# A change to a kernel

A Trainium2 kernel in Tile for eight cores. Each change is traced through the code before it is run; then its result is given, and at the end why.

## The inputs

From the reference program:

~~~python
D_MODEL = 1024
BATCH = 1
SEQ = 1024
DEPTH = 1
HEAD_DIM = 64
N_ATTN_HEADS = 8
ATTN_WIDTH = N_ATTN_HEADS * HEAD_DIM
LRU_WIDTH = D_MODEL - ATTN_WIDTH
N_LRU_BLOCKS = 8
LRU_BLOCK = LRU_WIDTH // N_LRU_BLOCKS
MIX_WIDTH = ATTN_WIDTH + LRU_WIDTH
IN_WIDTH = 3 * ATTN_WIDTH + 2 * LRU_WIDTH
CONV_WIDTH = 4
LRU_C = 8.0
D_FF = 4 * D_MODEL
BLOCK_Q = 128
EPS = 1e-6
kernel_name = 'hymba_style_rglru_stickbreaking_block'
_drawn_inputs = setup_float32
def setup_float32(seed: int = 0) -> dict:
    key = jax.random.key(0)
    ks = jax.random.split(key, 17)
    f32 = jnp.float32
    nrm = lambda kk, shape, s: jax.random.normal(kk, shape, f32) * s
    a0 = jax.random.uniform(ks[10], (DEPTH, LRU_WIDTH), f32, minval=0.9, maxval=0.999)
    return {
        'x': jax.random.normal(ks[0], (BATCH, SEQ, D_MODEL), f32),
        'norm1_g': 1.0 + nrm(ks[1], (DEPTH, D_MODEL), 0.02),
        'w_in': nrm(ks[2], (DEPTH, D_MODEL, IN_WIDTH), D_MODEL ** -0.5),
        'conv_w': nrm(ks[3], (DEPTH, CONV_WIDTH, LRU_WIDTH), CONV_WIDTH ** -0.5),
        'conv_b': nrm(ks[4], (DEPTH, LRU_WIDTH), 0.01),
        'w_rg': nrm(ks[5], (DEPTH, N_LRU_BLOCKS, LRU_BLOCK, LRU_BLOCK), LRU_BLOCK ** -0.5),
        'b_rg': nrm(ks[6], (DEPTH, LRU_WIDTH), 0.01),
        'w_ig': nrm(ks[7], (DEPTH, N_LRU_BLOCKS, LRU_BLOCK, LRU_BLOCK), LRU_BLOCK ** -0.5),
        'b_ig': nrm(ks[8], (DEPTH, LRU_WIDTH), 0.01),
        'lru_lambda': jnp.log(a0) - jnp.log1p(-a0),
        'q_norm_g': 1.0 + nrm(ks[11], (DEPTH, HEAD_DIM), 0.02),
        'k_norm_g': 1.0 + nrm(ks[12], (DEPTH, HEAD_DIM), 0.02),
        'w_out': nrm(ks[13], (DEPTH, MIX_WIDTH, D_MODEL), MIX_WIDTH ** -0.5),
        'norm2_g': 1.0 + nrm(ks[14], (DEPTH, D_MODEL), 0.02),
        'w_up': nrm(ks[15], (DEPTH, D_MODEL, D_FF), D_MODEL ** -0.5),
        'w_down': nrm(ks[16], (DEPTH, D_FF, D_MODEL), D_FF ** -0.5),
    }
def setup_float32(seed=0):
    import zlib
    import numpy as np
    out = dict(_drawn_inputs(seed))
    spreads = {}
    factors = {'norm1_g': 4.154,
     'conv_b': 5.414,
     'b_rg': 33.672,
     'b_ig': 31.594,
     'q_norm_g': 8.0,
     'k_norm_g': 8.0,
     'norm2_g': 9.248}
    for name, (base, spread) in spreads.items():
        noise = np.random.default_rng([zlib.crc32(name.encode()), seed]).standard_normal(out[name].shape)
        drawn = base * np.exp(spread * noise) if base else spread * noise
        out[name] = __import__('jax').numpy.asarray(drawn.astype(out[name].dtype))
    for name, factor in factors.items():
        out[name] = (out[name] * factor).astype(out[name].dtype)
    return out
def setup_inputs():
    return {k: jnp.asarray(v).astype(jnp.bfloat16) for k, v in setup_float32(0).items()}
~~~

## The kernel

This version passes the check below. Lines that stand in the diff are not repeated here, as marked.

~~~python
from contextlib import ExitStack
import concourse.bass as bass
import concourse.tile as tile
from concourse import mybir
F32 = mybir.dt.float32
BF16 = mybir.dt.bfloat16
ALU = mybir.AluOpType
ACT = mybir.ActivationFunctionType
AX = mybir.AxisListType
_N_CORES = 8
EPS = 1e-6
ALL = ("core_a", "core_b", "hbm")
def input_shard_spec():
    return {
        "conv_w": (None, None, ALL),
        "conv_b": (None, ALL),
        "b_rg": (None, ALL),
        "b_ig": (None, ALL),
        "lru_lambda": (None, ALL),
        "w_rg": (None, ALL, None, None),
        "w_ig": (None, ALL, None, None),
        "w_up": (None, None, "hbm"),
        "w_down": (None, "hbm", None),
    }
def rev(ap):
    a = [list(d) for d in ap.ap]
    step, num = a[-1]
    a[-1] = [-step, num]
    return bass.AP(tensor=ap.tensor, offset=ap.offset + step * (num - 1), ap=a)
def kernel(tc, ins, outs):
    nc = tc.nc
    out = outs[0][0]
    x = ins["x"][0]
    w_in = ins["w_in"][0]
    w_out = ins["w_out"][0]
    w_up = ins["w_up"][0]
    w_down = ins["w_down"][0]
    V, S, G, T, Y = nc.vector, nc.scalar, nc.gpsimd, nc.tensor, nc.sync
    with ExitStack() as es:
        cst = es.enter_context(tc.sbuf_pool(name="cst", bufs=1))
        l1 = es.enter_context(tc.sbuf_pool(name="l1", bufs=1))
        wk = es.enter_context(tc.sbuf_pool(name="wk", bufs=2))
# ... lines 43 to 79 stand in the diff
        lnb = cst.tile([128, 1], F32, name="lnb")
        V.memset(lnb[:], 1e-18)
        Ib = []
        for b in range(2):
# ... lines 84 to 99 stand in the diff
        dg = cst.tile([128, 128], BF16, name="dg")
        V.tensor_scalar(out=dg[:], in0=ident[:], scalar1=ss[:, 3:4], scalar2=None, op0=ALU.mult)
        hown = l1.tile([128, 2, 8, 64], BF16, tag="h2", name="hown")
# ... lines 103 to 178 stand in the diff
            V.tensor_reduce(out=st[:, 0, :], in_=sq[:].rearrange("p a (j b) -> p (a j) b", j=2), axis=AX.X, op=ALU.add)
# ... lines 180 to 185 stand in the diff
            for a in range(2):
# ... lines 187 to 196 stand in the diff
                z = ps.tile([128, 512], F32, tag="z", name=f"z{i}_{k0}")
                last = k0 + m == n
                T.matmul(z[:, 0:m], lhsT=qT[:, i * 128:(i + 1) * 128], rhs=kT[:, k0:k0 + m], start=True, stop=not last)
# ... lines 200 to 326 stand in the diff
~~~

## The check

Each version is built for the chip and then run in the instruction-level simulator with its race detector on. The run must end, and the outputs must be finite and agree with the reference within bounds. A version can fail by a data race, a semaphore race, a deadlock, NaN or inf, wrong values, a read of memory that it has not written, or a refusal by the build. The simulator fills memory that was never written with NaN and refuses most reads of bytes that still belong to an earlier tile. Tile gives a tile its slot at its first write; tiles of one tag take their slots in the order in which the code first writes them, while other ready work may be reordered; a deadlock over slots is found when the kernel is built.

## Change 1, to the kernel above

~~~diff
--- before.py
+++ after.py
@@ -43,37 +43,21 @@
         sm = es.enter_context(tc.sbuf_pool(name="sm", bufs=2))
         ps = es.enter_context(tc.psum_pool(name="ps", bufs=2))
         pid_y = Y.partition_id()
-        pid_s = S.partition_id()
-        xown = l1.tile([128, 1024], BF16, tag="x2b", name="xown")
-        for c in range(2):
-            Y.dma_start(out=xown[c * 64:(c + 1) * 64, :], in_=x[bass.ds(pid_y * 64 + c * 512, 64), :])
-        win = cst.tile([128, 8, 5, 64], BF16, name="win")
-        w_in_v = w_in.rearrange("(k p) c -> p k c", p=128)
-        for j in (3, 4, 0, 1, 2):
-            S.dma_start(out=win[:, :, j, :], in_=w_in_v[:, :, bass.ds(pid_s * 64 + j * 512, 64)])
-        prow = cst.tile([26, 128], BF16, name="prow")
-        Y.dma_start(out=prow[0:8, :], in_=ins["norm1_g"][0].rearrange("(r c) -> r c", c=128))
-        def dup(ap):
-            r = ap.shape[0]
-            return ap.unsqueeze(1).to_broadcast([r, 2, 64])
-        def prd(a, b):
-            return prow[a:b, :].rearrange("r (h c) -> r h c", h=2)
-        Y.dma_start(out=prd(16, 20), in_=dup(ins["conv_w"][0]))
-        for r, nm in ((20, "conv_b"), (21, "b_rg"), (22, "b_ig"), (23, "lru_lambda"), (24, "q_norm_g"), (25, "k_norm_g")):
-            Y.dma_start(out=prd(r, r + 1), in_=dup(ins[nm][:, :]))
-        Y.dma_start(out=prow[8:16, :], in_=ins["norm2_g"][0].rearrange("(r c) -> r c", c=128))
-        wrg = cst.tile([128, 128], BF16, name="wrg")
-        wig = cst.tile([128, 128], BF16, name="wig")
-        V.memset(wrg[:], 0.0)
-        V.memset(wig[:], 0.0)
-        for t, nm in ((wrg, "w_rg"), (wig, "w_ig")):
-            for h in range(2):
-                Y.dma_start(out=t[h * 64:(h + 1) * 64, h * 64:(h + 1) * 64], in_=ins[nm][0, 0])
+        es.enter_context(tc.manual_schedule())
+        S.preload_act_table_set("sigmoid_and_others")
+        hT = [cst.tile([128, 8, 8, 64], BF16, name=f"hT{c}") for c in range(2)]
+        mixr = [cst.tile([128, 8, 128], BF16, name=f"mixr{c}") for c in range(2)]
+        res = [[hT[c][:].rearrange("p r k t -> p r (k t)"), cst.tile([128, 8, 512], BF16, name=f"res{c}")[:]] for c in range(2)]
+        shared = [t[:] for t in hT + mixr] + [res[0][1], res[1][1]]
+        cc = es.enter_context(tc.collective(replica_groups=[list(range(8))], shared_outs=shared, sems=8))
+        sems = list(cc.sems)
+        wz = l1.tile([128, 512], BF16, tag="fin", name="wz")
+        V.memset(wz[:], 0.0)
         ident = cst.tile([128, 128], BF16, name="ident")
         mask = cst.tile([128, 128], BF16, name="mask")
         G.memset(ident[:], 1.0)
+        G.memset(mask[:], 0.0)
         G.affine_select(out=ident[:], in_=ident[:], pattern=[[-1, 128]], compare_op=ALU.is_equal, fill=0.0, base=0, channel_multiplier=1)
-        G.memset(mask[:], 0.0)
         G.affine_select(out=mask[:], in_=mask[:], pattern=[[-1, 128]], compare_op=ALU.is_gt, fill=-1e30, base=0, channel_multiplier=1)
         mhalf = cst.tile([128, 4], F32, name="mhalf")
         V.memset(mhalf[:], -0.5)
@@ -84,16 +68,43 @@
             t = cst.tile([128, 1025], F32, name=f"I{b}")
             V.memset(t[:, 1024:1025], 1.0)
             Ib.append(t)
-        hT = [cst.tile([128, 8, 8, 64], BF16, name=f"hT{c}") for c in range(2)]
-        mixr = [cst.tile([128, 8, 128], BF16, name=f"mixr{c}") for c in range(2)]
-        res = [[hT[c][:].rearrange("p r k t -> p r (k t)"), cst.tile([128, 8, 512], BF16, name=f"res{c}")[:]] for c in range(2)]
-        shared = [t[:] for t in hT + mixr] + [res[0][1], res[1][1]]
-        cc = es.enter_context(tc.collective(replica_groups=[list(range(8))], shared_outs=shared, sems=8))
-        sems = list(cc.sems)
+        X = [cst.tile([128, 259], BF16, name=f"X{c}") for c in range(2)]
+        V.memset(X[0][64:128, 0:3], 0.0)
+        wrg = cst.tile([128, 128], BF16, name="wrg")
+        wig = cst.tile([128, 128], BF16, name="wig")
+        V.memset(wrg[:], 0.0)
+        V.memset(wig[:], 0.0)
+        xown = l1.tile([128, 1024], BF16, tag="x2b", name="xown")
+        for c in range(2):
+            Y.dma_start(out=xown[c * 64:(c + 1) * 64, :], in_=x[bass.ds(pid_y * 64 + c * 512, 64), :])
+        prow1 = cst.tile([8, 128], BF16, name="prow1")
+        Y.dma_start(out=prow1[:], in_=ins["norm1_g"][0].rearrange("(r c) -> r c", c=128))
+        win = cst.tile([128, 8, 5, 64], BF16, name="win")
+        w_in_v = w_in.rearrange("(k p) c -> p k c", p=128)
+        for j in (3, 4, 0, 1, 2):
+            Y.dma_start(out=win[:, :, j, :], in_=w_in_v[:, :, bass.ds(pid_y * 64 + j * 512, 64)])
+        def dup(ap):
+            r = ap.shape[0]
+            return ap.unsqueeze(1).to_broadcast([r, 2, 64])
+        prow = cst.tile([18, 128], BF16, name="prow")
+        def prd(a, b):
+            return prow[a:b, :].rearrange("r (h c) -> r h c", h=2)
+        for r, nm in ((12, "conv_b"), (13, "b_rg"), (14, "b_ig"), (15, "lru_lambda"), (16, "q_norm_g"), (17, "k_norm_g")):
+            G.dma_start(out=prd(r, r + 1), in_=dup(ins[nm][:, :]))
+        Y.dma_start(out=prd(8, 12), in_=dup(ins["conv_w"][0]))
+        Y.dma_start(out=prow[0:8, :], in_=ins["norm2_g"][0].rearrange("(r c) -> r c", c=128))
+        for t, nm in ((wrg, "w_rg"), (wig, "w_ig")):
+            for h in range(2):
+                Y.dma_start(out=t[h * 64:(h + 1) * 64, h * 64:(h + 1) * 64], in_=ins[nm][0, 0])
+        def warm(n, nm):
+            t = ps.tile([128, 512], F32, tag="z", name=nm)
+            for _ in range(n):
+                T.matmul(t[:], lhsT=wz[:, 0:128], rhs=wz[:], start=True, stop=True)
+        warm(8, "warm0")
         ss = cst.tile([128, 4], F32, name="ss")
-        jk = cst.tile([128, 1024], BF16, name="jk")
-        S.activation(jk[:, 0:512], xown[:, 0:512], ACT.Square, accum_out=ss[:, 0:1])
-        V.scalar_tensor_tensor(out=jk[:, 512:1024], in0=xown[:, 512:1024], scalar=1.0, in1=xown[:, 512:1024], op0=ALU.mult, op1=ALU.mult, accum_out=ss[:, 1:2])
+        jk = [sm.tile([128, 512], BF16, tag="sq", name=f"jk{b}") for b in range(2)]
+        S.activation(jk[0][:], xown[:, 0:512], ACT.Square, accum_out=ss[:, 0:1])
+        V.scalar_tensor_tensor(out=jk[1][:], in0=xown[:, 512:1024], scalar=1.0, in1=xown[:, 512:1024], op0=ALU.mult, op1=ALU.mult, accum_out=ss[:, 1:2])
         V.tensor_tensor(out=ss[:, 2:3], in0=ss[:, 0:1], in1=ss[:, 1:2], op=ALU.add)
         V.tensor_scalar(out=ss[:, 2:3], in0=ss[:, 2:3], scalar1=1.0 / 1024, scalar2=EPS, op0=ALU.mult, op1=ALU.add)
         G.tensor_tensor(out=ss[:, 3:4], in0=ss[:, 2:3], in1=mhalf[:, 0:1], op=ALU.pow)
@@ -103,76 +114,94 @@
         hps = [ps.tile([128, 4, 2, 64], F32, tag="mm", bufs=3, name=f"hps{b}") for b in range(2)]
         for k in range(8):
             T.matmul(hps[k // 4][:, k % 4].rearrange("p c t -> p (c t)"), lhsT=xown[:, k * 128:(k + 1) * 128], rhs=dg[:], start=True, stop=True)
+        pp1_ps = ps.tile([128, 8], BF16, tag="ms", bufs=1, name="pp1_ps")
+        T.transpose(pp1_ps[:], prow1[:], ident[0:8, 0:8])
+        warm(4, "warm1")
+        pp_ps = ps.tile([128, 18], BF16, tag="ms", bufs=1, name="pp_ps")
+        T.transpose(pp_ps[:], prow[:], ident[0:18, 0:18])
+        warm(8, "warm2")
         for c in range(2):
             V.tensor_copy(out=hown[:, c, 0:4, :], in_=hps[0][:, :, c, :])
             S.copy(hown[:, c, 4:8, :], hps[1][:, :, c, :])
-        for c in range(2):
             inc = cc.remote_dma_broadcast_einops(hT[c][:].rearrange("p r k t -> p r (k t)"), hown[:, c].rearrange("p k t -> p (k t)"), remote_sem=sems[c], repeat="R p f -> S p R f")
             cc.wait_inc(sems[c], inc, acquire=[hT[c][:]])
+        scr = cst.tile([1, 8], BF16, name="scr")
         xo = [cst.tile([128, 1024], BF16, name=f"xo{c}") for c in range(2)]
         wo = cst.tile([128, 8, 1024], BF16, name="wo")
         wu = cst.tile([128, 8, 2048], BF16, name="wu")
         wd = cst.tile([128, 16, 1024], BF16, name="wd")
-        first = hT[0][0:1, 0, 0, 0:1]
-        V.tensor_copy(out=wo[0:1, 0, 0:1], in_=first)
-        V.tensor_copy(out=wo[64:65, 0, 0:1], in_=first)
-        V.tensor_copy(out=wu[0:1, :, 0:1], in_=first.unsqueeze(1).to_broadcast([1, 8, 1]))
-        V.tensor_copy(out=wd[0:1, :, 0:1], in_=first.unsqueeze(1).to_broadcast([1, 16, 1]))
+        def load_wu(n):
+            Y.dma_start(out=wu[:, :, n * 512:(n + 1) * 512], in_=w_up.rearrange("(k p) f -> p k f", p=128)[:, :, n * 512:(n + 1) * 512])
+        def load_wd(hf, q):
+            Y.dma_start(out=wd[:, 8 * q:8 * q + 8, hf * 512:(hf + 1) * 512], in_=w_down.rearrange("(m p) d -> p m d", p=128)[:, 8 * q:8 * q + 8, hf * 512:(hf + 1) * 512])
+        Y.dma_start(out=scr[0:1, 0:1], in_=hT[0][0:1, 0, 0, 0:1])
         for c in range(2):
             Y.dma_start(out=xo[c][:], in_=x[bass.ds((pid_y // 2) * 128 + c * 512, 128), :])
         for h in range(2):
             Y.dma_start(out=wo[h * 64:(h + 1) * 64], in_=w_out[h * 512:(h + 1) * 512, :].rearrange("(k p) d -> p k d", p=64))
-        w_up_v = w_up.rearrange("(k p) f -> p k f", p=128)
-        for k in range(0, 8, 2):
-            Y.dma_start(out=wu[:, k:k + 2, :], in_=w_up_v[:, k:k + 2, :])
-        w_down_v = w_down.rearrange("(m p) d -> p m d", p=128)
-        for m in range(0, 16, 4):
-            Y.dma_start(out=wd[:, m:m + 4], in_=w_down_v[:, m:m + 4])
-        pp_ps = ps.tile([128, 26], BF16, tag="ms", bufs=1, name="pp_ps")
-        T.transpose(pp_ps[:], prow[:], ident[0:26, 0:26])
-        pp = cst.tile([128, 26], F32, name="pp")
+        load_wu(0)
+        def late_weights():
+            Y.dma_start(out=scr[0:1, 1:2], in_=mixr[0][0:1, 0, 0:1])
+            for n in range(1, 4):
+                load_wu(n)
+            for hf in range(2):
+                for q in range(2):
+                    load_wd(hf, q)
+        pp1 = cst.tile([128, 8], F32, name="pp1")
+        V.tensor_copy(out=pp1[:], in_=pp1_ps[:])
+        for k in range(8):
+            V.tensor_scalar(out=win[:, k], in0=win[:, k], scalar1=pp1[:, k:k + 1], scalar2=None, op0=ALU.mult)
+        pp = cst.tile([128, 18], F32, name="pp")
         V.tensor_copy(out=pp[:], in_=pp_ps[:])
-        for k in range(8):
-            V.tensor_scalar(out=win[:, k], in0=win[:, k], scalar1=pp[:, k:k + 1], scalar2=None, op0=ALU.mult)
         gqk = cst.tile([128, 1], F32, name="gqk")
-        V.tensor_tensor(out=gqk[:], in0=pp[:, 24:25], in1=pp[:, 25:26], op=ALU.mult)
+        V.tensor_tensor(out=gqk[:], in0=pp[:, 16:17], in1=pp[:, 17:18], op=ALU.mult)
+        bh = cst.tile([128, 2], F32, name="bh")
+        V.tensor_scalar(out=bh[:], in0=pp[:, 13:15], scalar1=0.5, scalar2=None, op0=ALU.mult)
+        dcv = cst.tile([128, 4, 128], BF16, name="dcv")
+        for k in range(4):
+            V.tensor_scalar(out=dcv[:, k, :], in0=ident[:], scalar1=pp[:, 8 + k:9 + k], scalar2=None, op0=ALU.mult)
         sp2 = cst.tile([128, 1], F32, name="sp2")
-        S.activation(sp2[:], pp[:, 23:24], ACT.Softplus, scale=-1.0)
+        S.activation(sp2[:], pp[:, 15:16], ACT.Softplus, scale=-1.0)
+        S.preload_act_table_set("sigmoid_and_others")
         V.tensor_scalar(out=sp2[:], in0=sp2[:], scalar1=2.0, scalar2=None, op0=ALU.mult)
         nsp4 = cst.tile([128, 1], F32, name="nsp4")
         V.tensor_scalar(out=nsp4[:], in0=sp2[:], scalar1=-2.0, scalar2=None, op0=ALU.mult)
-        bh = cst.tile([128, 2], F32, name="bh")
-        V.tensor_scalar(out=bh[:], in0=pp[:, 21:23], scalar1=0.5, scalar2=None, op0=ALU.mult)
-        dcv = cst.tile([128, 4, 128], BF16, name="dcv")
-        for k in range(4):
-            V.tensor_scalar(out=dcv[:, k, :], in0=ident[:], scalar1=pp[:, 16 + k:17 + k], scalar2=None, op0=ALU.mult)
         vt = cst.tile([128, 8, 64], BF16, name="vt")
         qT = cst.tile([64, 1024], BF16, name="qT")
         kT = cst.tile([64, 1024], BF16, name="kT")
         mix = [cst.tile([128, 4, 2, 128], BF16, name=f"mix{c}") for c in range(2)]
-        X = [cst.tile([128, 259], BF16, name=f"X{c}") for c in range(2)]
-        V.memset(X[0][64:128, 0:3], 0.0)
         gls = [cst.tile([128, 256], BF16, name=f"gl{c}") for c in range(2)]
-        def proj_xg(c):
+        carry = cst.tile([128, 4], F32, name="carry")
+        live = {}
+        def hr(c):
+            for h in range(2):
+                t = wk.tile([128, 8, 4, 64], BF16, tag="hr", name=f"hr{c}{h}")
+                V.tensor_copy(out=t[:], in_=hT[c][:, 4 * h:4 * h + 4].rearrange("p r k t -> p k r t"))
+                live["hr", c, h] = t
+        def xg_mm(c):
             xg = ps.tile([128, 512], F32, tag="mm", bufs=3, name=f"xg{c}")
             for k in range(8):
                 T.matmul(xg[:], lhsT=win[:, k, 3:5, :].rearrange("p j c -> p (j c)"), rhs=hT[c][:, :, k, :], start=(k == 0), stop=(k == 7))
-            Xc = X[c]
-            V.tensor_copy(out=Xc[0:64, 3:259], in_=xg[0:64, 256:512])
+            live["xg", c] = xg
+        def xg_ev(c):
+            Xc, xg = X[c], live["xg", c]
+            V.tensor_copy(out=Xc[0:64, 0:259], in_=xg[0:64, 253:512])
             S.copy(Xc[64:128, 3:259], xg[0:64, 0:256])
-            V.tensor_copy(out=Xc[0:64, 0:3], in_=xg[0:64, 253:256])
             if c == 0:
                 V.tensor_copy(out=X[1][64:128, 0:3], in_=xg[0:64, 509:512])
             S.copy(gls[c][0:64, :], xg[64:128, 256:512])
-            V.tensor_copy(out=gls[c][64:128, :], in_=xg[64:128, 0:256])
-        def proj(c, h):
+            S.copy(gls[c][64:128, :], xg[64:128, 0:256])
+        def qkv_mm(c, h):
             i = 4 * c + 2 * h
-            hr = wk.tile([128, 8, 4, 64], BF16, tag="hr", name=f"hr{i}")
-            V.tensor_copy(out=hr[:], in_=hT[c][:, 4 * h:4 * h + 4].rearrange("p r k t -> p k r t"))
+            t = live["hr", c, h]
             pj = ps.tile([128, 2, 256], F32, tag="mm", bufs=3, name=f"pj{i}")
             for a in range(2):
                 for k in range(8):
-                    T.matmul(pj[:, a, 0:192], lhsT=hr[:, k, 2 * a:2 * a + 2, :].rearrange("p r t -> p (r t)"), rhs=win[:, k, 0:3, :].rearrange("p j c -> p (j c)"), start=(k == 0), stop=(k == 7))
+                    T.matmul(pj[:, a, 0:192], lhsT=t[:, k, 2 * a:2 * a + 2, :].rearrange("p r t -> p (r t)"), rhs=win[:, k, 0:3, :].rearrange("p j c -> p (j c)"), start=(k == 0), stop=(k == 7))
+            live["pj", c, h] = pj
+        def qkv_sq(c, h):
+            i = 4 * c + 2 * h
+            pj = live["pj", c, h]
             sq = sm.tile([128, 2, 128], F32, tag="sq", name=f"sq{i}")
             S.activation(sq[:], pj[:, :, 0:128], ACT.Square)
             st = sm.tile([128, 2, 4], F32, tag="st", name=f"st{i}")
@@ -180,6 +209,10 @@
             V.tensor_scalar(out=st[:, 0, :], in0=st[:, 0, :], scalar1=64.0 * EPS, scalar2=None, op0=ALU.add)
             G.tensor_tensor(out=st[:, 1, :], in0=st[:, 0, :], in1=mhalf[:], op=ALU.pow)
             S.copy(vt[:, i:i + 2, :], pj[:, :, 128:192])
+            live["st", c, h] = st
+        def qk_n(c, h):
+            i = 4 * c + 2 * h
+            pj, st = live["pj", c, h], live["st", c, h]
             qk = sm.tile([128, 2, 2, 64], BF16, tag="qk", name=f"qk{i}")
             V.tensor_tensor(out=qk[:], in0=pj[:, :, 0:128].rearrange("p a (j b) -> p a j b", j=2), in1=st[:, 1, :].rearrange("p (a j) -> p a j", a=2).unsqueeze(3).to_broadcast([128, 2, 2, 64]), op=ALU.mult)
             qkT = ps.tile([128, 2, 128], BF16, tag="ms", bufs=1, name=f"qkT{i}")
@@ -187,10 +220,8 @@
                 T.transpose(qkT[:, a, :], qk[:, a].rearrange("p j b -> p (j b)"), ident[:])
             V.tensor_scalar(out=qT[:, i * 128:(i + 2) * 128], in0=qkT[0:64].rearrange("p a t -> p (a t)"), scalar1=gqk[0:64, :], scalar2=None, op0=ALU.mult)
             S.copy(kT[:, i * 128:(i + 2) * 128], qkT[64:128].rearrange("p a t -> p (a t)"))
-        def attn(i):
-            c = i // 4
+        def Z(i):
             n = (i + 1) * 128
-            o = 1024 - n
             s = wk.tile([128, 1024], F32, tag="s", name=f"s{i}")
             for k0 in range(0, n, 512):
                 m = min(512, n - k0)
@@ -200,127 +231,254 @@
                 if last:
                     T.matmul(z[:, m - 128:m], lhsT=ident[:], rhs=mask[:], start=False, stop=True)
                 S.activation(s[:, k0:k0 + m], z[:, 0:m], ACT.Sigmoid, scale=-8.0)
+            live["s", i] = s
+        def SC(i):
+            n = (i + 1) * 128
+            o = 1024 - n
             I = Ib[i % 2]
-            sr = rev(s[:, 0:n])
+            sr = rev(live["s", i][:, 0:n])
             V.tensor_tensor_scan(out=rev(I[:, o:1024]), data0=sr, data1=sr, initial=1.0, op0=ALU.mult, op1=ALU.min)
             w = wk.tile([128, 1024], BF16, tag="w", name=f"w{i}")
             G.tensor_tensor(out=w[:, 0:n], in0=I[:, o + 1:1025], in1=I[:, o:1024], op=ALU.subtract)
+            live["w", i] = w
+        def W(i, eng=None):
+            w = live["w", i]
             tp = ps.tile([128, 8, 128], BF16, tag="tp", name=f"wtp{i}")
             for k in range(i + 1):
                 T.transpose(tp[:, k, :], w[:, k * 128:(k + 1) * 128], ident[:])
             wT = wk.tile([128, 8, 128], BF16, tag="wT", name=f"wT{i}")
-            if i % 2 == 0:
+            if eng is V:
+                V.tensor_copy(out=wT[:, 0:i + 1], in_=tp[:, 0:i + 1])
+            else:
                 S.copy(wT[:, 0:i + 1], tp[:, 0:i + 1])
-            else:
-                V.tensor_copy(out=wT[:, 0:i + 1], in_=tp[:, 0:i + 1])
+            live["wT", i] = wT
+        def PV(i):
+            c, wT = i // 4, live["wT", i]
             po = ps.tile([64, 128], F32, tag="ms", bufs=1, name=f"po{i}")
             for k in range(i + 1):
                 T.matmul(po[:], lhsT=vt[:, k, :], rhs=wT[:, k, :], start=(k == 0), stop=(k == i))
             S.copy(mix[c][0:64, i % 4, :, :], po[:].unsqueeze(1).to_broadcast([64, 2, 128]))
-        carry = cst.tile([128, 4], F32, name="carry")
-        def lru(c):
+        def lt(nm, c, dt=F32):
+            t = l1.tile([128, 256], dt, tag=nm, name=f"{nm}{c}")
+            live[nm, c] = t
+            return t
+        def lru_u(c):
             gl, Xc = gls[c][:], X[c]
             u_ps = ps.tile([128, 256], F32, tag="mm", bufs=3, name=f"u_ps{c}")
             for k in range(4):
                 T.matmul(u_ps[:], lhsT=dcv[:, k, :], rhs=Xc[:, k:k + 256], start=(k == 0), stop=(k == 3))
-            u = l1.tile([128, 256], BF16, tag="u", name=f"u{c}")
-            S.activation(u[:], u_ps[:], ACT.Identity, bias=pp[:, 20:21])
+            u = lt("u", c, BF16)
+            S.activation(u[:], u_ps[:], ACT.Identity, bias=pp[:, 12:13])
+            g2 = lt("g2", c)
+            S.activation(g2[:], gl, ACT.Square, scale=0.044715 ** 0.5)
+            V.scalar_tensor_tensor(out=g2[:], in0=g2[:], scalar=1.0, in1=gl, op0=ALU.add, op1=ALU.mult)
+        def lru_g(c):
+            u = live["u", c]
             ri = ps.tile([128, 2, 256], F32, tag="mm", bufs=3, name=f"ri{c}")
             T.matmul(ri[:, 0, :], lhsT=wrg[:], rhs=u[:], start=True, stop=True)
             T.matmul(ri[:, 1, :], lhsT=wig[:], rhs=u[:], start=True, stop=True)
-            tr = l1.tile([128, 256], F32, tag="tr", name=f"tr{c}")
-            ti = l1.tile([128, 256], F32, tag="ti", name=f"ti{c}")
-            S.activation(tr[:], ri[:, 0, :], ACT.Tanh, bias=bh[:, 0:1], scale=0.5)
-            S.activation(ti[:], ri[:, 1, :], ACT.Tanh, bias=bh[:, 1:2], scale=0.5)
-            th = l1.tile([128, 256], F32, tag="th", name=f"th{c}")
-            S.activation(th[:], tr[:], ACT.Tanh, bias=sp2[:], scale=sp2[:])
-            l1t = l1.tile([128, 256], F32, tag="l1t", name=f"l1t{c}")
-            l2t = l1.tile([128, 256], F32, tag="l2t", name=f"l2t{c}")
+            S.activation(lt("tr", c)[:], ri[:, 0, :], ACT.Tanh, bias=bh[:, 0:1], scale=0.5)
+            S.activation(lt("ti", c)[:], ri[:, 1, :], ACT.Tanh, bias=bh[:, 1:2], scale=0.5)
+        def lru_t(c):
+            gl = gls[c][:]
+            S.activation(lt("th", c)[:], live["tr", c][:], ACT.Tanh, bias=sp2[:], scale=sp2[:])
+            tg = lt("tg", c)
+            S.activation(tg[:], live["g2", c][:], ACT.Tanh, scale=(2.0 / 3.141592653589793) ** 0.5)
+        def lru_v(c):
+            tg, b = live["tg", c], lt("b", c)
+            V.scalar_tensor_tensor(out=b[:], in0=live["ti", c][:], scalar=1.0, in1=live["u", c][:], op0=ALU.add, op1=ALU.mult)
+            V.scalar_tensor_tensor(out=tg[:], in0=tg[:], scalar=1.0, in1=gls[c][:], op0=ALU.add, op1=ALU.mult)
+        def lru_e(c):
+            th, l1t, l2t, a, sq = live["th", c], lt("l1t", c), lt("l2t", c), lt("a", c), lt("sqt", c)
+            S.preload_act_table_set("natural_log_exp_and_others")
             S.activation(l1t[:], th[:], ACT.Ln, bias=lnb[:])
             S.activation(l2t[:], th[:], ACT.Ln, bias=1.0)
             V.scalar_tensor_tensor(out=l1t[:], in0=l1t[:], scalar=0.5, in1=l2t[:], op0=ALU.mult, op1=ALU.subtract)
-            sq = l1.tile([128, 256], F32, tag="sqt", name=f"sqt{c}")
-            a = l1.tile([128, 256], F32, tag="a", name=f"a{c}")
-            S.activation(sq[:], l1t[:], ACT.Exp)
-            S.activation(a[:], tr[:], ACT.Exp, scale=nsp4[:], bias=nsp4[:])
-            b = l1.tile([128, 256], F32, tag="b", name=f"b{c}")
-            V.scalar_tensor_tensor(out=b[:], in0=ti[:], scalar=1.0, in1=u[:], op0=ALU.add, op1=ALU.mult)
-            V.tensor_tensor(out=b[:], in0=b[:], in1=sq[:], op=ALU.mult)
-            g2 = l1.tile([128, 256], F32, tag="g2", name=f"g2{c}")
-            S.activation(g2[:], gl, ACT.Square, scale=0.044715 ** 0.5)
-            V.scalar_tensor_tensor(out=g2[:], in0=g2[:], scalar=1.0, in1=gl, op0=ALU.add, op1=ALU.mult)
-            tg = l1.tile([128, 256], F32, tag="tg", name=f"tg{c}")
-            S.activation(tg[:], g2[:], ACT.Tanh, scale=(2.0 / 3.141592653589793) ** 0.5)
-            V.scalar_tensor_tensor(out=tg[:], in0=tg[:], scalar=1.0, in1=gl, op0=ALU.add, op1=ALU.mult)
-            h = l1.tile([128, 256], F32, tag="h", name=f"h{c}")
+            S.activation(a[:], live["tr", c][:], ACT.Exp, scale=nsp4[:], bias=nsp4[:])
+        def lru_f(c):
+            S.activation(live["sqt", c][:], live["l1t", c][:], ACT.Exp)
+            S.preload_act_table_set("sigmoid_and_others")
+        def lru_h(c):
+            a, b, sq, tg = live["a", c], live["b", c], live["sqt", c], live["tg", c]
+            V.scalar_tensor_tensor(out=b[:], in0=b[:], scalar=0.5, in1=sq[:], op0=ALU.mult, op1=ALU.mult)
+            h = lt("h", c)
             init = 0.0 if c == 0 else carry[64:128, 1:2]
             V.tensor_tensor_scan(out=h[64:128, :], data0=a[64:128, :], data1=b[64:128, :], initial=init, op0=ALU.mult, op1=ALU.add)
             V.tensor_copy(out=carry[0:64, 0:1], in_=h[64:128, 255:256])
-            V.tensor_tensor_scan(out=h[0:64, :], data0=a[0:64, :], data1=b[0:64, :], initial=carry[0:64, 0:1], op0=ALU.mult, op1=ALU.add)
-            if c == 0:
-                V.tensor_copy(out=carry[64:128, 1:2], in_=h[0:64, 255:256])
             for q in range(2):
-                p0 = 64 * (1 - q)
-                sl = slice(p0, p0 + 64)
+                sl = slice(64 * (1 - q), 64 * (1 - q) + 64)
+                if q == 1:
+                    V.tensor_tensor_scan(out=h[sl, :], data0=a[sl, :], data1=b[sl, :], initial=carry[0:64, 0:1], op0=ALU.mult, op1=ALU.add)
+                    if c == 0:
+                        V.tensor_copy(out=carry[64:128, 1:2], in_=h[0:64, 255:256])
                 for e in range(2):
-                    V.scalar_tensor_tensor(out=mix[c][64:128, 2 * q:2 * q + 2, e, :], in0=h[sl, :].rearrange("p (a b) -> p a b", a=2), scalar=0.5, in1=tg[sl, :].rearrange("p (a b) -> p a b", a=2), op0=ALU.mult, op1=ALU.mult)
+                    (G if q == 0 else V).tensor_tensor(out=mix[c][64:128, 2 * q:2 * q + 2, e, :], in0=h[sl, :].rearrange("p (a b) -> p a b", a=2), in1=tg[sl, :].rearrange("p (a b) -> p a b", a=2), op=ALU.mult)
         def a2a(c):
             inc = cc.remote_dma_broadcast_einops(mixr[c][:], mix[c][:].rearrange("p a b t -> p (a b t)"), remote_sem=sems[2 + c], rearrange="R p (S t) -> S p R t")
             cc.wait_inc(sems[2 + c], inc, acquire=[mixr[c][:]])
-        def mlp(c):
-            mr = mixr[c]
-            x2 = l1.tile([128, 1024], F32, tag="x2", name=f"x2{c}")
-            x2b = l1.tile([128, 1024], BF16, tag="x2b", name=f"x2b{c}")
-            h2 = l1.tile([128, 8, 128], BF16, tag="h2", name=f"h2{c}")
-            s2 = sm.tile([128, 4], F32, tag="s2", name=f"s2{c}")
-            tp = ps.tile([128, 8, 128], BF16, tag="tp", name=f"htp{c}")
-            for hf in range(2):
-                y = ps.tile([128, 512], F32, tag="mm", bufs=3, name=f"y{c}{hf}")
-                sl = slice(hf * 512, hf * 512 + 512)
-                T.matmul(y[:], lhsT=ident[:], rhs=xo[c][:, sl], start=True, stop=False)
+        def y_mm(c, hf):
+            y = ps.tile([128, 512], F32, tag="mm", bufs=3, name=f"y{c}{hf}")
+            sl = slice(hf * 512, hf * 512 + 512)
+            T.matmul(y[:], lhsT=ident[:], rhs=xo[c][:, sl], start=True, stop=False)
+            for k in range(8):
+                T.matmul(y[:], lhsT=mixr[c][:, k, :], rhs=wo[:, k, sl], start=False, stop=(k == 7))
+            if hf == 0:
+                live["x2", c] = l1.tile([128, 1024], F32, tag="x2", name=f"x2{c}")
+                live["x2b", c] = l1.tile([128, 1024], BF16, tag="x2b", name=f"x2b{c}")
+                live["h2", c] = l1.tile([128, 8, 128], BF16, tag="h2", name=f"h2{c}")
+                live["s2", c] = sm.tile([128, 4], F32, tag="s2", name=f"s2{c}")
+            S.copy(live["x2b", c][:, sl], y[:])
+            S.mul(live["x2", c][:, sl], y[:], 0.5)
+        def y_sq(c, hf):
+            sl = slice(hf * 512, hf * 512 + 512)
+            jk = sm.tile([128, 512], BF16, tag="sq", name=f"jk{c}{hf}")
+            S.activation(jk[:], live["x2", c][:, sl], ACT.Square, scale=2.0, accum_out=live["s2", c][:, hf:hf + 1])
+        def y_t(c, hf):
+            if hf == 0:
+                live["htp", c] = ps.tile([128, 8, 128], BF16, tag="tp", name=f"htp{c}")
+            tp, x2b, h2 = live["htp", c], live["x2b", c], live["h2", c]
+            for k in range(4 * hf, 4 * hf + 4):
+                T.transpose(tp[:, k, :], x2b[:, k * 128:(k + 1) * 128], ident[:])
+            V.tensor_tensor(out=h2[:, 4 * hf:4 * hf + 4, :], in0=tp[:, 4 * hf:4 * hf + 4, :], in1=pp[:, 4 * hf:4 * hf + 4].unsqueeze(2).to_broadcast([128, 4, 128]), op=ALU.mult)
+        def up_mm(c, n):
+            h2 = live["h2", c]
+            if n == 0:
+                live["actT", c] = l1.tile([128, 16, 128], BF16, tag="actT", name=f"actT{c}")
+            up = ps.tile([128, 4, 128], F32, tag="mm", bufs=3, name=f"up{c}{n}")
+            for j in range(4):
+                m = 4 * n + j
                 for k in range(8):
-                    T.matmul(y[:], lhsT=mr[:, k, :], rhs=wo[:, k, sl], start=False, stop=(k == 7))
-                V.tensor_copy(out=x2b[:, sl], in_=y[:])
-                S.mul(x2[:, sl], y[:], 0.5)
-                S.activation(jk[:, sl], y[:], ACT.Square, accum_out=s2[:, hf:hf + 1])
-                for k in range(4 * hf, 4 * hf + 4):
-                    T.transpose(tp[:, k, :], x2b[:, k * 128:(k + 1) * 128], ident[:])
-                V.tensor_tensor(out=h2[:, 4 * hf:4 * hf + 4, :], in0=tp[:, 4 * hf:4 * hf + 4, :], in1=pp[:, 8 + 4 * hf:12 + 4 * hf].unsqueeze(2).to_broadcast([128, 4, 128]), op=ALU.mult)
+                    T.matmul(up[:, j, :], lhsT=wu[:, k, m * 128:(m + 1) * 128], rhs=h2[:, k, :], start=(k == 0), stop=(k == 7))
+            live["up", c, n] = up
+        def up_ev(c, n):
+            ru = wk.tile([128, 4, 128], BF16, tag="ru", name=f"ru{c}{n}")
+            S.activation(ru[:], live["up", c, n][:], ACT.Relu)
+            V.tensor_tensor(out=live["actT", c][:, 4 * n:4 * n + 4, :], in0=ru[:], in1=ru[:], op=ALU.mult)
+        def r2_v(c):
+            s2 = live["s2", c]
             r2 = sm.tile([128, 2], F32, tag="r2", name=f"r2{c}")
             V.tensor_tensor(out=r2[:, 0:1], in0=s2[:, 0:1], in1=s2[:, 1:2], op=ALU.add)
             V.tensor_scalar(out=r2[:, 0:1], in0=r2[:, 0:1], scalar1=1.0 / 1024, scalar2=EPS, op0=ALU.mult, op1=ALU.add)
             V.reciprocal(out=r2[:, 1:2], in_=r2[:, 0:1])
-            actT = l1.tile([128, 16, 128], BF16, tag="actT", name=f"actT{c}")
-            for n in range(4):
-                up = ps.tile([128, 4, 128], F32, tag="mm", bufs=3, name=f"up{c}{n}")
-                for j in range(4):
-                    m = 4 * n + j
-                    for k in range(8):
-                        T.matmul(up[:, j, :], lhsT=wu[:, k, m * 128:(m + 1) * 128], rhs=h2[:, k, :], start=(k == 0), stop=(k == 7))
-                ru = wk.tile([128, 4, 128], BF16, tag="ru", name=f"ru{c}{n}")
-                S.activation(ru[:], up[:], ACT.Relu)
-                V.tensor_tensor(out=actT[:, 4 * n:4 * n + 4, :], in0=ru[:], in1=ru[:], op=ALU.mult)
-            for hf in range(2):
-                dn = ps.tile([128, 512], F32, tag="mm", bufs=3, name=f"dn{c}{hf}")
-                sl = slice(hf * 512, hf * 512 + 512)
-                for m in range(16):
-                    T.matmul(dn[:], lhsT=actT[:, m, :], rhs=wd[:, m, sl], start=(m == 0), stop=(m == 15))
-                po = wk.tile([128, 512], BF16, tag="po", name=f"pout{c}{hf}")
-                V.scalar_tensor_tensor(out=po[:], in0=dn[:], scalar=r2[:, 1:2], in1=x2[:, sl], op0=ALU.mult, op1=ALU.add)
-                s = sems[4 + 2 * c + hf]
-                inc = cc.remote_dma_broadcast_einops(res[c][hf], po[:], remote_sem=s, repeat="R p f -> S p R f")
-                cc.wait_inc(s, inc, acquire=[res[c][hf]])
-                rv = res[c][hf].rearrange("p (a b) f -> p a b f", b=2)
-                fin = l1.tile([128, 4, 512], BF16, tag="fin", name=f"fin{c}{hf}")
-                V.tensor_tensor(out=fin[:], in0=rv[:, :, 0], in1=rv[:, :, 1], op=ALU.add)
-                Y.dma_start(out=out[c * 512:(c + 1) * 512, sl].rearrange("(a p) f -> p a f", p=128), in_=fin[:])
-        for c in range(2):
-            proj_xg(c)
-            for h in range(2):
-                proj(c, h)
-            lru(c)
-            for i in range(4 * c, 4 * c + 4):
-                attn(i)
-            a2a(c)
-        for c in range(2):
-            mlp(c)
+            live["r2", c] = r2
+        def dn_mm(c, hf):
+            sl = slice(hf * 512, hf * 512 + 512)
+            dn = ps.tile([128, 512], F32, tag="mm", bufs=3, name=f"dn{c}{hf}")
+            for m in range(16):
+                T.matmul(dn[:], lhsT=live["actT", c][:, m, :], rhs=wd[:, m, sl], start=(m == 0), stop=(m == 15))
+            po = wk.tile([128, 512], BF16, tag="po", name=f"pout{c}{hf}")
+            V.scalar_tensor_tensor(out=po[:], in0=dn[:], scalar=live["r2", c][:, 1:2], in1=live["x2", c][:, sl], op0=ALU.mult, op1=ALU.add)
+            s = sems[4 + 2 * c + hf]
+            inc = cc.remote_dma_broadcast_einops(res[c][hf], po[:], remote_sem=s, repeat="R p f -> S p R f")
+            cc.wait_inc(s, inc, acquire=[res[c][hf]])
+        def fin(c, hf):
+            sl = slice(hf * 512, hf * 512 + 512)
+            rv = res[c][hf].rearrange("p (a b) f -> p a b f", b=2)
+            f = l1.tile([128, 4, 512], BF16, tag="fin", name=f"fin{c}{hf}")
+            V.tensor_tensor(out=f[:], in0=rv[:, :, 0], in1=rv[:, :, 1], op=ALU.add)
+            Y.dma_start(out=out[c * 512:(c + 1) * 512, sl].rearrange("(a p) f -> p a f", p=128), in_=f[:])
+        hr(0)
+        xg_mm(0)
+        qkv_mm(0, 0)
+        xg_ev(0)
+        qkv_mm(0, 1)
+        qkv_sq(0, 0)
+        lru_u(0)
+        qkv_sq(0, 1)
+        hr(1)
+        xg_mm(1)
+        qk_n(0, 0)
+        lru_g(0)
+        Z(0)
+        Z(1)
+        qk_n(0, 1)
+        SC(0)
+        SC(1)
+        lru_t(0)
+        W(0)
+        Z(2)
+        Z(3)
+        lru_v(0)
+        SC(2)
+        SC(3)
+        W(1)
+        lru_e(0)
+        PV(0)
+        PV(1)
+        lru_f(0)
+        qkv_mm(1, 0)
+        W(2)
+        PV(2)
+        xg_ev(1)
+        W(3)
+        lru_h(0)
+        PV(3)
+        a2a(0)
+        late_weights()
+        qkv_sq(1, 0)
+        qkv_mm(1, 1)
+        lru_u(1)
+        qk_n(1, 0)
+        lru_g(1)
+        qkv_sq(1, 1)
+        Z(4)
+        lru_t(1)
+        qk_n(1, 1)
+        SC(4)
+        Z(5)
+        lru_v(1)
+        lru_e(1)
+        lru_f(1)
+        y_mm(0, 0)
+        y_mm(0, 1)
+        y_t(0, 0)
+        SC(5)
+        y_t(0, 1)
+        y_sq(0, 0)
+        y_sq(0, 1)
+        lru_h(1)
+        up_mm(0, 0)
+        Z(6)
+        W(4)
+        up_ev(0, 0)
+        SC(6)
+        up_mm(0, 1)
+        W(5)
+        PV(4)
+        Z(7)
+        up_ev(0, 1)
+        SC(7)
+        up_mm(0, 2)
+        PV(5)
+        W(6)
+        up_ev(0, 2)
+        up_mm(0, 3)
+        PV(6)
+        W(7)
+        up_ev(0, 3)
+        r2_v(0)
+        PV(7)
+        a2a(1)
+        dn_mm(0, 0)
+        dn_mm(0, 1)
+        y_mm(1, 0)
+        y_mm(1, 1)
+        y_t(1, 0)
+        y_t(1, 1)
+        y_sq(1, 0)
+        y_sq(1, 1)
+        up_mm(1, 0)
+        up_ev(1, 0)
+        fin(0, 0)
+        up_mm(1, 1)
+        up_ev(1, 1)
+        fin(0, 1)
+        up_mm(1, 2)
+        up_ev(1, 2)
+        up_mm(1, 3)
+        up_ev(1, 3)
+        r2_v(1)
+        dn_mm(1, 0)
+        dn_mm(1, 1)
+        fin(1, 0)
+        fin(1, 1)
~~~

### Trace

1. Hunks in order.
 - Setup: `manual_schedule`, a table preload, and the collective moved up. `wz` is on l1 tag "fin", and the memsets move.
 - Loads: X's memset moves up, and the wrg/wig memsets now stand ahead of the loads. `prow` is split into `prow1` (8 rows) and `prow` (18 rows), and `win` now loads on Y. `warm` uses psum tag "z", and `jk` moves to sm tag "sq".
 - Broadcast: `pp1_ps` and `pp_ps` use tag "ms" (bufs=1). `scr` gates replace the V marker copies, and wu/wd loads are cut by columns.
 - Parameters are renumbered. proj, attn, lru and mlp are split into small functions that pass tiles through `live`, called in an explicit order. Tags mm, z, tp, ms, hr, s, w, wT and the l1 tags are used in that new order.

2. Parameter indices. `prow` holds norm2 at 0:8, conv_w 8:12, conv_b 12, b_rg 13, b_ig 14, lambda 15, q 16, k 17. The readers are `pp[:, 8 + k:9 + k]`, `pp[:, 12:13]`, `pp[:, 13:15]`, `pp[:, 15:16]`, `pp[:, 16:17]` with `17:18`, and `pp[:, 4 * hf:4 * hf + 4]`. Each matches its row. All 18 rows are filled by DMA before `T.transpose(pp_ps[:], prow[:], ident[0:18, 0:18])`; all 8 of `prow1` likewise.

3. Does tag "ms" with one slot stall? `pp1_ps` is written, then `pp_ps`, while the reader `V.tensor_copy(out=pp1[:], in_=pp1_ps[:])` stands later in the code. PE at `pp_ps` therefore waits for that V copy. Ahead of it on V are the wz/I/X/wrg memsets, the norm statistics, dg and the two `hown` copies. Those need `hps[0]`, which PE wrote before `pp1_ps`. None needs `pp_ps` or warm2, so V reaches the copy and frees the slot. With order kept per engine no cycle exists. A builder that demanded one global order would refuse, but no printed line says that it does. The next "ms" tile, qkT0, comes after the pp copy.

4. Tag "w" (2 slots). w0 and w1 come from SC(0) and SC(1); W(0) reads w0; SC(2) writes w2 in w0's slot; SC(3) writes w3 before `W(1)` in the code. G at w3 waits for PE's wtp1 transposes. PE has Z(2) and Z(3) before those. They need z banks freed by sigmoids on S, and s2/s3 slots freed by V's scans SC(0) and SC(1). S has the lru_t tanhs and the wT0 copy before them, neither needing w2 or w3. V's scan SC(3) needs s3 from Z(3) and G's finished w1 read of I1. PE reaches W(1), so G goes on. Later, w4 follows W(2), w5 W(3), w6 W(4) and w7 W(5).

5. Tag "mm" (3 slots).
 - hps0, hps1 and xg0 fill it. pj0 and pj2 follow the hown copies; u_ps0 follows `xg_ev(0)`.
 - At `xg_mm(1)`, pj0 and pj2 are still live. u_ps0 is released by S's Identity, so xg1 has a slot from the free pool. Even a slot held by pj0 would be freed by V's `qk` multiply, which waits only for hr(1), hT[1] and the pow.
 - ri0 follows qk_n(0,0). pj4 and pj6 fit beside xg1 and are released by qk_n(1,0) and qk_n(1,1).
 - From y00 to dn11 each evacuation precedes shortage. With mm 3, z 2, tp 2 and ms 1, the banks number 8.

6. Remaining tags. "hr": hr1x follows both qkv_mm(0,·). "s": Z(2) follows SC(0), Z(7) follows SC(5). "wT": W(2) follows PV(0), W(7) follows PV(5). l1 "tr", "ti", "tg", "b", "a" and "sqt" of c=1 come after lru_h(0), and "u" after lru_v(0). "x2", "x2b", "h2" of c=1 come in y_mm(1,0), after dn_mm(0,1). "fin" passes from wz to fin00 after the warms. "sq" is 1024 bytes in both forms. Dropping the old 2048-byte jk outweighs the small additions.

7. Data before use. `xg[0:64, 253:512]` into `Xc[0:64, 0:259]` joins the two old copies exactly. X[0][64:128, 0:3] is memset, X[1][64:128, 0:3] comes from xg_ev(0). Z(4) and Z(5) need columns to 768: qk_n(1,0) wrote 512:768. Z(6) follows qk_n(1,1). PV(7) follows both qkv_sq(1,·). a2a(1) follows PV(7) and lru_h(1).

8. Arithmetic. The 0.5 moves from `mix` into `b[:] * 0.5 * sq`. The scan is linear and its carry is scaled alike, so h halves and h·tg equals the old value. `ACT.Square, scale=2.0` on x2 = y/2 gives y².

9. G's new product reads h and tg at 64:128 in SBUF and writes mix at 64:128: no PSUM is involved, and GPSIMD is barred from that, as the Trainium skill states. V's half reads both inputs at partition 0 and writes at 64, a shift which the old code's scalar_tensor_tensor made too; the inputs share a quadrant. `S.copy(gls[c][64:128, :], ...)` reads PSUM on S, which the skill allows.

10. Tables. Softplus and Ln/Exp leave the sigmoid set, and preloads bring it back. Between lru_e(0) and lru_f(0) S runs only PV copies. The skill says that copies are in every set and tanh is in the sigmoid set.

11. The gate DMA reads hT[0], which aliases res[0][0]. Could a peer's `po` land first? The reader is tracked as an access of hT[0] before the collective into that memory, and a collective gives ready signals that its peers wait for. The second gate reads mixr[0], which nothing overwrites. The gates hold only Y, and xo, wo and wu(0) are issued before the mixr gate, so y_mm(0) does not depend on it circularly. late_weights fills wu columns 512:2048 and all four wd blocks.

12. Weighed: the code order overruns slots in two places, pp_ps and w3, and each waits on an engine that can advance. The riskiest is `pp_ps` in the single "ms" slot, closed by `V.tensor_copy(out=pp1[:], in_=pp1_ps[:])`, which needs only earlier PE work. A build-time slot deadlock is the leading alternative; the expectation is a pass.

Verdict before the run: it passes the check (chance of passing: 75 in 100).

### Result

The version failed with a data race.

~~~text
concourse.bass_interp.WorkerRaceCondition: Worker process crashed during simulation: 2 (exit code 1), 3 (exit code 1), 4 (exit code 1), 5 (exit code 1), 6 (exit code 1)
Worker 2 raised bass_rust.RaceCondition: Multi-core race on hT0_114: prior op issued by core 1, current op issued by core 0 (detected on core 1)
WRITE(hT0_114) without proper synchronization with prior op READ(hT0_114) that updates DMAHW6_88 to 32, but this WRITE only waited on DMAHW6_88 >= 16. The prior op is SDMA packets on HWDGE queue of SP (qSPDynamicHW) engines 0 (#14 on engine 0).
Prior Instruction I-234 :  SP DMACopy wait:S[DMAHW6_88]>=16 out=[dt.bfloat16@scr_228_set:[[8, 1], [1, 1]]] in=[dt.bfloat16@hT0_114_set:[[4096, 1], [1, 1]]] queue=qSPDynamicHW mode=Copy oob_is_err=True cce_op=AluOpType.bypass single_packet=False ant_dge_precooked=False  update:S[DMAHW6_88]+=16 layer=timed_kernel
Current Instruction I-934 :  PL RemoteDMABroadcastHostgenTriggerAnt wait:S[DVE_88]>=94 out=[dt.bfloat16@hT0_114_set:[[4096, 128], [1, 4096]]] in=[dt.bfloat16@pout00_932_set:[[512, 128], [1, 512]]] contiguous_bytes=1024 remote_sem=105 remote_sem_name=collective_4_88 local_sem_update=SyncUpdate(sync_type='semaphore', id=130, ant_name='DMAHOSTGEN1_88', update_mode='sem-add-imm', update_value=16, update_reg=None) src_stride_d=0 src_stride_i=262144 src_stride_j=0 dst_stride_s=1024 dst_stride_i=262144 dst_stride_j=0 dim_i=128 dim_j=1 dst_shared=False cce=0 cce_dtype=0 replica_group_size=8 port_peer_ [cut]
Prior Instruction Traceback:
File "kernel.py", line 137, in kernel
Y.dma_start(out=scr[0:1, 0:1], in_=hT[0][0:1, 0, 0, 0:1])
Current Instruction Traceback:
File "kernel.py", line 462, in kernel
dn_mm(0, 0)
File "kernel.py", line 372, in dn_mm
inc = cc.remote_dma_broadcast_
~~~

## Trying a fix

The prior operation is core 1's gate, `Y.dma_start(out=scr[0:1, 0:1], in_=hT[0][0:1, 0, 0, 0:1])`, I-234, which reads hT0 and completes at DMAHW6_88 = 32. The current one is core 0's broadcast I-934 from `dn_mm(0, 0)`, which writes `res[0][0]`, a view of the same `hT[0]`, in core 1. Its order reaches only count 16, so the gate's read may still be in flight. Likely the ready signal does not carry that DMA's completion, and nothing reads `scr`. The change put this DMA where V copies of `first` had been. The read must sit on a path that core 0's broadcast waits for. On V it precedes the `hr(0)` reads of `hT[0]` in one queue, and Y can gate on its copy. `mixr[0]`, read by the second gate, receives no later broadcast.

~~~diff
--- before.py
+++ after.py
@@ -135,5 +135,6 @@
         def load_wd(hf, q):
             Y.dma_start(out=wd[:, 8 * q:8 * q + 8, hf * 512:(hf + 1) * 512], in_=w_down.rearrange("(m p) d -> p m d", p=128)[:, 8 * q:8 * q + 8, hf * 512:(hf + 1) * 512])
-        Y.dma_start(out=scr[0:1, 0:1], in_=hT[0][0:1, 0, 0, 0:1])
+        V.tensor_copy(out=scr[0:1, 0:1], in_=hT[0][0:1, 0, 0, 0:1])
+        Y.dma_start(out=scr[0:1, 2:3], in_=scr[0:1, 0:1])
         for c in range(2):
             Y.dma_start(out=xo[c][:], in_=x[bass.ds((pid_y // 2) * 128 + c * 512, 128), :])
~~~

No DMA then reads `hT[0]`; V reads it before `hr(0)`, and Y still waits before the loads. V now waits for the first broadcast before copying `pp1_ps`, so PE waits there for the single "ms" slot; both `hown` copies precede the wait, so no cycle arises. `scr` has 8 columns and uses 0, 1 and 2. The remaining risk is a later race or slot fault that the stopped run had not reached. Chance of passing: 74 in 100.

The patched version passed the check.

The run confirms that the race is gone once V, not a DMA, reads `hT[0]`; the patched version was not run on a chip. What the ready signal waits for stays unshown. The patch cures the fault but gives up an overlap: V's parameter copies and `win` scaling, and PE's `pp_ps` and `warm(8, "warm2")`, now stand behind the first broadcast. A copy just before `hr(0)`, with the Y DMA that reads `scr` and the loads behind it moved after that copy, would be another place; it was not run.

## Why change 1 failed

The deciding rule, taken from the message, is that a remote write must be ordered after completion of each prior receiver-side read of those bytes. The chain that the code prints from core 1 to core 0 runs through `hr`, the projections, `mix`, `a2a` and `y_mm`, and this DMA read, whose completion nothing in it waits for, lies outside it. Later DMAs on Y do not help: a later packet's write on the gate's own ring does come after the gate's read, but nothing in this chain that core 1 sends to core 0 waits for those DMAs. Before the change, V made the reads through `first`, and in the code they stand ahead of V work on which `mix` depends; that version passed the check.

On a chip only the checker objects: no printed line reads `scr`, so a late value there changes no output.

The trace in hindsight. Step 11 asked the right question, "Could a peer's `po` land first?", and closed it wrongly with "The reader is tracked as an access of hT[0] before the collective into that memory, and a collective gives ready signals that its peers wait for." That a ready signal waits for this DMA's completion was assumed; no printed line shows it, and the message shows the order missing.

Following the `scr` DMA forward would have exposed it: core 1's `a2a` sends and core 0's `y_mm` and `dn_mm` depend only on V's and PE's reads. Comparing the removed `V.tensor_copy(out=wo[0:1, 0, 0:1], in_=first)` would also have shown the reader moving from V to a DMA.

Step 12 then ranked the `pp_ps` slot as riskiest. The build got past it, and the patched version passed even with V's `pp1` copy placed behind the wait for `hT[0]`; step 3's argument that no cycle exists holds.

To carry over. When a change adds or moves a read of a shared collective buffer, trace that read's completion to every peer's later push into the same bytes, aliases included; a DMA read whose result nobody uses is the easy one to miss. Do not credit a ready signal with covering it unless a line or message shows that it does.
